# A change to a kernel

A Trainium2 kernel in Tile. Each change is traced through the code before it is run; then its result is given, and at the end why.

## The inputs

From the reference program:

~~~python
D_MODEL = 1024
BATCH = 1
SEQ = 512
DEPTH = 2
GRID_W = 64
CTX_LEN = 256
N_MIXERS = 2
NORM_EPS = 1e-6
FFN_HIDDEN = -(-8 * D_MODEL // (3 * 256)) * 256
LRU_WIDTH = D_MODEL
LRU_BLOCK = 256
LRU_BLOCKS = LRU_WIDTH // LRU_BLOCK
CONV_W = 4
CONV_LEFT = 1
RG_C = 8.0
MLA_HEADS = 8
Q_LORA = 384
KV_LORA = 256
QK_NOPE = 128
QK_ROPE = 64
V_HEAD = 128
SM_SCALE = (QK_NOPE + QK_ROPE) ** -0.5
Q_BLOCK = 128
ROPE_THETA = 10000.0
kernel_name = 'hybrid_rglru_mla_prefix_dit'
_drawn_inputs = setup_inputs
def setup_inputs(seed: int = 0) -> dict:
    key = jax.random.key(seed)
    ks = jax.random.split(key, 24)
    f32 = jnp.float32
    n_lru = (DEPTH + 1) // 2
    n_mla = DEPTH // 2
    r = LRU_WIDTH
    def nrm(k, shape, fan_in):
        return jax.random.normal(k, shape, f32) * fan_in ** -0.5
    def gain(k, shape):
        return 1.0 + 0.05 * jax.random.normal(k, shape, f32)
    a0 = jax.random.uniform(ks[14], (n_lru, 2, r), f32, 0.9, 0.999)
    s = a0 ** (1.0 / RG_C)
    lam = jnp.log(s) - jnp.log1p(-s)
    return {
        'x': jax.random.normal(ks[0], (BATCH, SEQ, D_MODEL), f32),
        'c': jax.random.normal(ks[1], (BATCH, D_MODEL), f32),
        'ctx': jax.random.normal(ks[2], (BATCH, CTX_LEN, D_MODEL), f32),
        'c_ctx': jax.random.normal(ks[3], (D_MODEL,), f32),
        'ada_w': nrm(ks[4], (DEPTH, D_MODEL, 6 * D_MODEL), D_MODEL),
        'ada_b': 0.01 * jax.random.normal(ks[5], (DEPTH, 6 * D_MODEL), f32),
        'norm_mix_g': gain(ks[6], (DEPTH, D_MODEL)),
        'norm_ffn_g': gain(ks[7], (DEPTH, D_MODEL)),
        'ffn_w_in': nrm(ks[8], (DEPTH, D_MODEL, 2 * FFN_HIDDEN), D_MODEL),
        'ffn_w_out': nrm(ks[9], (DEPTH, FFN_HIDDEN, D_MODEL), FFN_HIDDEN),
        'lru_w_in': nrm(ks[10], (n_lru, D_MODEL, 2 * r), D_MODEL),
        'lru_conv_w': nrm(ks[11], (n_lru, CONV_W, r), CONV_W),
        'lru_conv_b': 0.01 * jax.random.normal(ks[12], (n_lru, r), f32),
        'lru_gate_w': nrm(ks[13], (n_lru, 2, 2, LRU_BLOCKS, LRU_BLOCK, LRU_BLOCK), LRU_BLOCK),
        'lru_gate_b': 0.01 * jax.random.normal(ks[15], (n_lru, 2, 2, r), f32),
        'lru_lambda': lam,
        'lru_w_out': nrm(ks[16], (n_lru, r, D_MODEL), r),
        'mla_w_in': nrm(ks[17], (n_mla, D_MODEL, Q_LORA + KV_LORA + QK_ROPE), D_MODEL),
        'mla_q_norm_g': gain(ks[18], (n_mla, Q_LORA)),
        'mla_kv_norm_g': gain(ks[19], (n_mla, KV_LORA)),
        'mla_w_uq': nrm(ks[20], (n_mla, Q_LORA, MLA_HEADS * (QK_NOPE + QK_ROPE)), Q_LORA),
        'mla_w_ukv': nrm(ks[21], (n_mla, KV_LORA, MLA_HEADS * (QK_NOPE + V_HEAD)), KV_LORA),
        'mla_w_o': nrm(ks[22], (n_mla, MLA_HEADS * V_HEAD, D_MODEL), MLA_HEADS * V_HEAD),
        'final_norm_g': gain(ks[23], (D_MODEL,)),
    }
def setup_inputs(seed=0):
    import zlib
    import numpy as np
    out = dict(_drawn_inputs(seed))
    spreads = {}
    factors = {'norm_ffn_g': 2.865,
     'lru_conv_b': 2.921,
     'lru_gate_b': 8.0,
     'mla_q_norm_g': 8.0,
     'mla_kv_norm_g': 8.0}
    for name, (base, spread) in spreads.items():
        noise = np.random.default_rng([zlib.crc32(name.encode()), seed]).standard_normal(out[name].shape)
        drawn = base * np.exp(spread * noise) if base else spread * noise
        out[name] = jnp.asarray(drawn.astype(out[name].dtype))
    for name, factor in factors.items():
        out[name] = (out[name] * factor).astype(out[name].dtype)
    return out
~~~

## The kernel

This version passes the check below. Parts that the changes do not touch are left out, as marked.

~~~python
import math
from contextlib import ExitStack
import concourse.bass as bass
import concourse.tile as tile
from concourse import mybir
from concourse.masks import make_identity
from concourse._compat import with_exitstack
F32 = mybir.dt.float32
F32R = mybir.dt.float32r
AF = mybir.ActivationFunctionType
ALU = mybir.AluOpType
AX = mybir.AxisListType
P = 128
D = 1024
KT = D // P
SEQ = 512
CTX = 256
T = SEQ + CTX
NT = T // P
HID = 2816
EPS = 1e-6
HEADS = 8
NOPE = 128
ROPE = 64
SM_SCALE = (NOPE + ROPE) ** -0.5
LAT = slice(0, SEQ)
CTXS = slice(SEQ, T)
PARTS = (LAT, CTXS)
NB_W = 4
NB_RAW = 2
NB_ADA = 2
class Stream:
    def __init__(self, nc, raw_pool, w_pool):
        self.nc, self.raw_pool, self.w_pool = nc, raw_pool, w_pool
        self.loads, self.units = [], []
        self.loaded = self.split = self.base = 0
        self.raw, self.tiles, self.freed, self.pending = {}, {}, set(), []
    def load(self, cols, emit):
        self.loads.append([cols, emit, 0])
        return len(self.loads) - 1
    def unit(self, load, n, pieces):
        self.units.append((load, n, pieces))
        self.loads[load][2] += 1
        return len(self.units) - 1
    def fill(self):
        while self.loaded < len(self.loads) and self.loaded < min(self.raw, default=self.loaded) + NB_RAW:
            cols, emit, _ = self.loads[self.loaded]
            t = self.raw_pool.tile([P, 2048], F32, name=f"raw{self.loaded}", tag="raw")
            emit(t)
            self.raw[self.loaded] = t
            self.loaded += 1
    def advance(self, limit=1 << 30):
        nc = self.nc
        self.flush()
        while self.split < min(len(self.units), self.base + NB_W, limit):
# ... lines 56 to 58 left out
            hi = self.w_pool.tile([P, 1024], F32R, name=f"wh{i}", tag="wh")
            lo = self.w_pool.tile([P, 1024], F32R, name=f"wl{i}", tag="wl")
# ... lines 61 to 67 left out
    def _low(self, i):
        load, n, pieces = self.units[i]
        raw, (hi, lo) = self.raw[load], self.tiles[i]
        for dst, src in pieces:
            self.nc.vector.tensor_tensor(dst(lo), src(raw), dst(hi).bitcast(F32), op=ALU.subtract)
        self.loads[load][2] -= 1
        if self.loads[load][2] == 0:
            del self.raw[load]
            self.fill()
    def flush(self):
        while self.pending:
            self._low(self.pending.pop(0))
    def get(self, i):
        if i in self.pending:
            self.flush()
        return self.tiles[i]
    def done(self, i):
        self.freed.add(i)
        while self.base in self.freed:
            self.freed.discard(self.base)
            del self.tiles[self.base]
            self.base += 1
        self.advance()
HOOK = None
@with_exitstack
def kernel_body(ctx, tc, x, c, ctx_in, c_ctx, ada_w, ada_b, norm_mix_g, norm_ffn_g, ffn_w_in,
# ... lines 94 to 98 left out
    def hook(name, ap):
        if HOOK is not None:
            HOOK(nc, name, ap)
    const = ctx.enter_context(tc.tile_pool(name="const", bufs=1))
    raw_pool = ctx.enter_context(tc.tile_pool(name="raw", bufs=NB_RAW))
    w_pool = ctx.enter_context(tc.tile_pool(name="w", bufs=NB_W))
    big = ctx.enter_context(tc.tile_pool(name="big", bufs=1))
    tmp = ctx.enter_context(tc.tile_pool(name="tmp", bufs=2))
    hstack, adastack = ExitStack(), ExitStack()
    hpool = hstack.enter_context(tc.tile_pool(name="h0", bufs=1, side="right"))
    hh = hpool.tile([P, KT, T], F32R, name="hh0")
    hl = hpool.tile([P, KT, T], F32R, name="hl0")
    ada_pool = adastack.enter_context(tc.tile_pool(name="ada", bufs=NB_ADA, side="right"))
    psm = ctx.enter_context(tc.tile_pool(name="psm", bufs=3, space=bass.MemoryType.PSUM))
    psa = ctx.enter_context(tc.tile_pool(name="psa", bufs=1, space=bass.MemoryType.PSUM))
    psx = ctx.enter_context(tc.tile_pool(name="psx", bufs=1, space=bass.MemoryType.PSUM))
    def ps_main(name):
        return psm.tile([P, 1024], F32, name=name, tag="main")
    def ps_aux(name):
        return psx.tile([P, 512], F32, name=name, tag="aux")
    ident = const.tile([P, P], F32, name="ident")
    make_identity(nc, ident)
    ones = const.tile([P, P], F32, name="ones")
# ... lines 122 to 124 left out
    xpool = xload.enter_context(tc.tile_pool(name="xload", bufs=1))
    rows_c = xpool.tile([16, P], F32, name="rows_c")
    rows_b = xpool.tile([P, P], F32, name="rows_b")
    rows_d = xpool.tile([101, P], F32, name="rows_d")
    nc.scalar.dma_start(rows_c[0:8, :], c.rearrange("o (k p) -> (o k) p", p=P))
    nc.scalar.dma_start(rows_c[8:16, :], c_ctx.rearrange("(k p) -> k p", p=P))
    xtok = xpool.tile([P, NT, D], F32, name="xtok")
# ... lines 132 to 135 left out
    NQ, QK = 4, 2
    ada0_tiles = {}
    def ada0_load(q):
        for kq in range(KT // QK):
            t = xpool.tile([P, QK, 2, 256], F32, name=f"ada0_{q}_{kq}", tag="ada0", bufs=8)
            for ch in range(2):
                c0 = ch * D + q * 256
                nc.sync.dma_start(t[:, :, ch, :], ada_w[0, kq * QK * P:(kq + 1) * QK * P, c0:c0 + 256]
                                  .rearrange("(k p) n -> p k n", p=P))
            ada0_tiles[q, kq] = t
# ... lines 146 to 148 left out
    def ada_fill():
        while ada_state["loaded"] < len(adas) and ada_state["loaded"] < ada_state["used"] + NB_ADA:
            i = ada_state["loaded"]
            l, ch, k = adas[i]
            t = ada_pool.tile([P, 1024], F32, name=f"ada{i}", tag="ada")
            nc.gpsimd.dma_start(t, ada_w[l, k * P:(k + 1) * P, ch * D:(ch + 1) * D])
            ada_tiles[i] = t
            ada_state["loaded"] += 1
# ... lines 157 to 159 left out
    for lo_, hi_, src in (
        (0, 8, final_norm_g.rearrange("(r p) -> r p", p=P)),
        (8, 40, lru_conv_w.rearrange("o w (r p) -> (o w r) p", p=P)),
        (40, 48, lru_conv_b.rearrange("o (r p) -> (o r) p", p=P)),
        (48, 80, lru_gate_b.rearrange("o d g (r p) -> (o d g r) p", p=P)),
        (80, 96, lru_lambda.rearrange("o d (r p) -> (o d r) p", p=P)),
# ... lines 166 to 170 left out
    def flat(t):
        return t[:, :]
    def std_units(w, col0, ncols, row0=0, kt=KT, ucols=P):
        ln = st.load(kt * ncols, lambda t: nc.sync.dma_start(
            t[:, :kt * ncols].rearrange("p (k n) -> p k n", k=kt),
            w[row0:row0 + kt * P, col0:col0 + ncols].rearrange("(k p) n -> p k n", p=P)))
        ids = []
        for u in range(ncols // ucols):
            dst = lambda t: t[:, :kt * ucols].rearrange("p (k n) -> p k n", k=kt)
            src = lambda t, u=u: t[:, :kt * ncols].rearrange("p (k n) -> p k n", k=kt)[
                :, :, u * ucols:(u + 1) * ucols]
            ids.append(st.unit(ln, kt * ucols, [(dst, src)]))
        return ids
    u_units, gate_units = [None] * 4, [[None] * 2 for _ in range(4)]
    g_units, lo_units = [[None] * 2 for _ in range(4)], [[None] * 2 for _ in range(4)]
    def lru_out_unit(n, half):
        return std_units(lru_w_out[0], half * 512, 512, row0=n * 256, kt=2, ucols=512)[0]
    def lru_gate_unit(n, d):
        def emit(t):
            for g in range(2):
                nc.sync.dma_start(t[:, g * 512:(g + 1) * 512].rearrange("p (k n) -> p k n", k=2),
                                  lru_gate_w[0, d, g, n].rearrange("(k p) n -> p k n", p=P))
        return st.unit(st.load(1024, emit), 1024, [(flat, lambda t: t[:, :1024])])
    STEPS = (
# ... lines 195 to 218 left out
    HPH = (8, 8, 6)
# ... lines 220 to 268 left out
    def wo_units(half):
        ids = []
        for q in range(2):
            ids += std_units(mla_w_o[0], q * 512, 512, row0=half * 512, kt=4, ucols=256)
        return ids
    add_mla()
    add_ffn(1)
    cols_b = const.tile([P, P], F32, name="cols_b")
    cols_d = const.tile([P, 101], F32, name="cols_d")
    csil = const.tile([P, KT, 32], F32, name="csil")
    dve.memset(csil, 0.0)
    srow = xpool.tile([16, P], F32, name="srow")
# ... lines 281 to 285 left out
    mod = const.tile([P, 2, 6, 2, KT], F32, name="mod")
    gm = const.tile([P, 4, 2, KT], F32, name="gm")
# ... lines 288 to 293 left out
    def ada0_step(q, kq):
        if kq == 0:
            ada_ps["q"] = psa.tile([P, 512], F32, name=f"psada0{q}", tag="ada")
        ps = ada_ps["q"]
        t = ada0_tiles.pop((q, kq)).rearrange("p k c n -> p k (c n)")
        for k2 in range(QK):
            k = kq * QK + k2
            for j in range(4):
                pe.matmul(ps[32 * j:32 * j + 32, :P], csil[:, k, :], t[:, k2, j * P:(j + 1) * P],
                          start=k == 0, stop=k == KT - 1)
    def ada0_evac(q):
        sb = tmp.tile([P, 256], F32, name=f"ada0sb{q}", tag="adasb", bufs=1)
        act.activation(sb[:, :P], ada_ps["q"][:, :P], AF.Copy)
        px = ps_aux(f"ada0x{q}")
        pe.transpose(px[:, :P], sb[:, :P], ident)
        pv = px[:, :P].rearrange("p (h j r) -> p h j r", h=2, j=2)
        for v in range(2):
            for ch in range(2):
                dve.tensor_tensor(mod[:, 0, ch, v, 2 * q:2 * q + 2], pv[:, ch, :, v],
                                  adab(0, ch)[:, 2 * q:2 * q + 2], op=ALU.add)
            dve.scalar_tensor_tensor(gm[:, 0, v, 2 * q:2 * q + 2], mod[:, 0, 1, v, 2 * q:2 * q + 2], 1.0,
                                     gcol(0)[:, 2 * q:2 * q + 2], op0=ALU.add, op1=ALU.mult)
    def ada_evac():
        if ada_state["evac"] is None:
            return
        i, l, ch, sb = ada_state["evac"]
        ada_state["evac"] = None
# ... lines 321 to 324 left out
        for v in range(2):
            dve.tensor_tensor(mod[:, l, ch, v, :].rearrange("p (j c) -> p j c", j=4), pv[:, :, :, v],
                              adab(l, ch).rearrange("p (j c) -> p j c", j=4), op=ALU.add)
        if ch in (1, 4):
            w = l + (2 if ch == 4 else 0)
            for v in range(2):
                dve.scalar_tensor_tensor(gm[:, w, v, :], mod[:, l, ch, v, :], 1.0, gcol(w),
                                         op0=ALU.add, op1=ALU.mult)
    def ada_step(n=1):
        for _ in range(n):
            ada_evac()
            i = ada_state["used"]
            if i >= len(adas):
                return
            ada_fill()
            l, ch, k = adas[i]
            if k == 0:
                ada_ps[0] = psa.tile([P, 512], F32, name=f"psada{i}", tag="ada")
            ps = ada_ps[0]
            t = ada_tiles.pop(i)
            for j in range(4):
                pe.matmul(ps[32 * j:32 * j + 32, :256], csil[:, k, :], t[:, j * 256:(j + 1) * 256],
# ... lines 347 to 349 left out
            if k == KT - 1:
                sb = tmp.tile([P, 256], F32, name=f"adasb{i}", tag="adasb", bufs=1)
                act.activation(sb, ps[:, :256], AF.Copy)
                ada_state["evac"] = (i, l, ch, sb)
    def ada_until(l, ch):
        n = (l * 6 + ch - 1) * KT - ada_state["used"]
        if n > 0:
            ada_step(n)
        if n >= 0:
            ada_evac()
    xT = big.tile([P, KT, T], F32, name="xT")
    ss6 = const.tile([P, NT], F32, name="ss6")
    junk = hh.rearrange("p k t -> p (k t)")
    for t in range(NT):
        act.activation(junk[:, t * D:(t + 1) * D], xtok[:, t, :], AF.Square, accum_out=ss6[:, t:t + 1])
    for rows, n, cols in ((rows_b, 128, cols_b), (rows_d, 101, cols_d)):
        pt = ps_aux(f"pt_{n}")
# ... lines 367 to 370 left out
    CTXG, LATG = (1, CTXS), (0, LAT)
    HALF0, HALF1 = (0, slice(0, 256)), (0, slice(256, SEQ))
    rst = const.tile([P, NT], F32, name="rst")
    acc = big.tile([P, T], F32, name="acc")
    def tiles_of(s):
        return range(s.start // P, s.stop // P)
    def rstd(ss, dst, n):
        dve.tensor_scalar(dst, ss, 1.0 / n, EPS, op0=ALU.mult, op1=ALU.add)
        act.activation(dst, dst, AF.Sqrt)
        dve.reciprocal(dst, dst)
    def col_rstd(sq, s, n, name):
        px = ps_aux(f"cst_{name}")
        r = tiles_of(s)
        for i, t in enumerate(r):
            pe.matmul(px[:, i:i + 1], sq[:, t * P:(t + 1) * P], ones[:, 0:1], start=True, stop=True)
        rstd(px[:, :len(r)], rst[:, r[0]:r[-1] + 1], n)
    def bcast(s, name, R, off):
        for i, t in enumerate(tiles_of(s)):
            dg = tmp.tile([P, P], F32, name=f"dg_{name}{t}", tag="dg")
            dve.tensor_scalar(dg, ident, rst[:, t:t + 1], None, op0=ALU.mult)
            pe.matmul(R[:, off + i * P:off + (i + 1) * P], ones, dg, start=True, stop=True)
    def norm_tile(k, w, l, ch, R, roff, group, hh, hl):
        v, s = group
        n = s.stop - s.start
        t = tmp.tile([P, T], F32, name=f"nt{w}_{k}_{s.start}", tag="nt")
        dve.scalar_tensor_tensor(t[:, :n], xT[:, k, s], gm[:, w, v, k:k + 1], R[:, roff:roff + n],
                                 op0=ALU.mult, op1=ALU.mult)
        act.activation(hh[:, k, s], t[:, :n], AF.Identity, bias=mod[:, l, ch, v, k:k + 1])
        return lambda: dve.scalar_tensor_tensor(
            hl[:, k, s], t[:, :n], mod[:, l, ch, v, k:k + 1], hh[:, k, s].bitcast(F32),
            op0=ALU.add, op1=ALU.subtract)
    class Norm:
        def __init__(self, w, l, ch, group, hh, hl, name):
            self.a = (w, l, ch)
            self.group, self.h, self.name = group, (hh, hl), name
        def stats(self):
            flush_acc()
            col_rstd(acc, self.group[1], D, self.name)
        def spread(self):
            self.R = ps_aux(f"R_{self.name}")
            bcast(self.group[1], self.name, self.R, 0)
        def tiles(self, k0, k1):
            low = None
            for k in range(k0, k1):
                nxt = norm_tile(k, *self.a, self.R, 0, self.group, *self.h)
                if low:
                    low()
                low = nxt
            if low:
                low()
    def boundary(last_group, na):
        n = len(last_group)
        i0, i1 = (0, 1) if n == 4 else (n // 4, n // 2)
        per = -(-KT // (n - i1 - 1)) if n - i1 > 1 else KT
# ... lines 425 to 436 left out
    def entry(units, na, nb):
        hh, hl = na.h
        def mm(j, k, g):
            u, ps, off, _ = units[j]
            wh, wl = st.get(u)
            mm3(ps, wk(wh, k), wk(wl, k), hh[:, k], hl[:, k], [g[1]], k == 0, k == KT - 1, off)
        ja = [j for j in range(len(units)) if units[j][3]]
        for n, j in enumerate(ja):
            for k in range(KT):
# ... lines 446 to 451 left out
        for k in range(KT + 1):
            if k < KT:
                low[k] = norm_tile(k, *nb.a, nb.R, 0, nb.group, hh, hl)
            if k:
                low[k - 1]()
                for j in range(len(units)):
                    mm(j, k - 1, nb.group)
    accs = []
    def flush_acc():
        while accs:
            accs.pop(0)()
    def residual(m, ps, l, ch, group, stat):
        v, s = group
        dve.scalar_tensor_tensor(xT[:, m, s], ps[:, s], mod[:, l, ch, v, m:m + 1], xT[:, m, s],
                                 op0=ALU.mult, op1=ALU.add)
        flush_acc()
        if stat:
            if m == 0:
                act.activation(acc[:, s], xT[:, m, s], AF.Square)
            else:
                sq = tmp.tile([P, T], F32, name=f"sq{l}{ch}{m}{s.start}", tag="nt")
                act.activation(sq[:, s], xT[:, m, s], AF.Square)
                accs.append(lambda: dve.tensor_tensor(acc[:, s], acc[:, s], sq[:, s], op=ALU.add))
    def mm3(ps, wh, wl, xh, xl, parts, first, last, off=0):
        for i, (a, b) in enumerate(((wh, xh), (wh, xl), (wl, xh))):
            for s in parts:
                pe.matmul(ps[:, off + s.start:off + s.stop], a, b[:, s],
                          start=first and i == 0, stop=last and i == 2)
    def wk(t, k, n=P):
        return t[:, k * n:(k + 1) * n]
    def prod(ps, unit, xh, xl, parts, kt=KT, off=0, at=None):
        wh, wl = st.get(unit)
        for k in range(kt):
            if at and k in at:
                at[k]()
            mm3(ps, wk(wh, k), wk(wl, k), xh[:, k], xl[:, k], parts, k == 0, k == kt - 1, off)
    SL = [LAT, CTXS]
    def xtr(k):
        ps = ps_main(f"xtr{k}")
        for t in range(NT):
            pe.transpose(ps[:, t * P:(t + 1) * P], xtok[:, t, k * P:(k + 1) * P], ident)
        if k % 2:
            act.activation(xT[:, k, :], ps[:, :T], AF.Copy)
        else:
            dve.tensor_copy(xT[:, k, :], ps[:, :T])
# ... lines 497 to 500 left out
    R0 = ps_main("R0")
    bcast(slice(0, T), "m0", R0, 0)
    Rs = acc
    act.activation(Rs, R0[:, :T], AF.Copy)
    for k in range(5, KT):
        xtr(k)
    p0 = [ps_main(f"p0_{i}") for i in range(3)]
    first3 = [u_units[0][0], u_units[0][1], g_units[0][0]]
    NKQ = KT // QK
    def first_mm(k, i):
        wh, wl = st.get(first3[i])
        mm3(p0[i], wk(wh, k), wk(wl, k), hh[:, k], hl[:, k], SL, k == 0, k == KT - 1)
    for kq in range(NKQ):
        ada0_step(0, kq)
# ... lines 515 to 517 left out
    for q in range(NQ):
        for k in (2 * q, 2 * q + 1):
            lows = [norm_tile(k, 0, 0, 0, Rs, g[1].start, g, hh, hl) for g in (LATG, CTXG)]
            for low in lows:
                low()
# ... lines 523 to 536 left out
    sp = const.tile([P, 16], F32, name="sp")
    lam = cols_d[:, 80:96]
    t1 = const.tile([P, 16], F32, name="t1")
    t2 = const.tile([P, 16], F32, name="t2")
    t3 = const.tile([P, 16], F32, name="t3")
    dve.tensor_scalar(t1, lam, -1.0, None, op0=ALU.mult)
    dve.tensor_tensor(t2, lam, t1, op=ALU.min)
    act.activation(t2, t2, AF.Exp)
    dve.tensor_scalar(t3, t2, 2.0, None, op0=ALU.add)
    dve.reciprocal(t3, t3)
    dve.tensor_tensor(t2, t2, t3, op=ALU.mult)
    dve.tensor_tensor(t3, t2, t2, op=ALU.mult)
    dve.tensor_scalar(sp, t3, 1.0 / 17, 1.0 / 15, op0=ALU.mult, op1=ALU.add)
    for kk in (13, 11, 9, 7, 5, 3, 1):
        dve.tensor_tensor(sp, sp, t3, op=ALU.mult)
        dve.tensor_scalar(sp, sp, 1.0 / kk, None, op0=ALU.add)
    dve.tensor_tensor(sp, sp, t2, op=ALU.mult)
    dve.tensor_scalar(t1, t1, 0.0, None, op0=ALU.max)
    dve.scalar_tensor_tensor(sp, sp, 2.0, t1, op0=ALU.mult, op1=ALU.add)
    m4 = const.tile([P, 16], F32, name="m4")
    p4 = const.tile([P, 16], F32, name="p4")
    m8 = const.tile([P, 16], F32, name="m8")
# ... lines 559 to 561 left out
    gbh = const.tile([P, 32], F32, name="gbh")
# ... lines 563 to 566 left out
    lp = lru.enter_context(tc.tile_pool(name="lru", bufs=1))
    lt = lambda nm, tag, bufs, dt=F32, sh=T: lp.tile([P, sh] if isinstance(sh, int) else sh, dt,
                                                     name=nm, tag=tag, bufs=bufs)
    def conv(k, ps, uh, ul, kk):
        y = lt(f"yc{k}", "yc", 2)
        act.activation(y, ps[:, :T], AF.Identity, scale=convw(1, k), bias=convb(k))
        for a, b in ((0, SEQ), (SEQ, T)):
            for tap, o in ((0, -1), (2, 1), (3, 2)):
                s0, s1 = max(a, a - o), min(b, b - o)
                dve.scalar_tensor_tensor(y[:, s0:s1], ps[:, s0 + o:s1 + o], convw(tap, k), y[:, s0:s1],
                                         op0=ALU.mult, op1=ALU.add)
        act.activation(uh[:, kk, :], y, AF.Copy)
        dve.tensor_tensor(ul[:, kk, :], y, uh[:, kk, :].bitcast(F32), op=ALU.subtract)
        return y
    def lru_out(n, m, mt, group, stat=False):
        wh, wl = st.get(lo_units[n][m // 4])
        ps = ps_main(f"lo{n}_{m}")
        groups = (LATG, CTXG) if group is None else (group,)
        for k in range(2):
            o = k * 512 + (m % 4) * P
            mm3(ps, wh[:, o:o + P], wl[:, o:o + P], mt[0][:, k], mt[1][:, k],
                [g[1] for g in groups], k == 0, k == 1)
        for g in groups:
            residual(m, ps, 0, 2, g, stat)
    gs = {}
    def gates1(n, d, kk, uh, ul):
        wh, wl = st.get(gate_units[n][d])
        gs["t", d, kk] = tt = []
        for g in range(2):
# ... lines 596 to 600 left out
            gi = (d * 2 + g) * 8 + 2 * n + kk
            act.activation(th, ps[:, :T], AF.Tanh, scale=0.5, bias=gbh[:, gi:gi + 1])
            tt.append(th)
        if kk == 1:
            st.done(gate_units[n][d])
    def gates2(n, d, kk, y):
        tr, ti = gs["t", d, kk]
        ci = d * 8 + 2 * n + kk
        cs = slice(ci, ci + 1)
        a = tmp.tile([P, T], F32, name=f"a{n}{d}{kk}", tag="nt")
        b = lt(f"b{n}{d}{kk}", "b", 3)
        gs["ab", d, kk] = (a, b)
        act.activation(b, tr, AF.Exp, scale=m8[:, cs], bias=m8[:, cs])
        act.activation(a, tr, AF.Exp, scale=m4[:, cs], bias=m4[:, cs])
        act.activation(tr, tr, AF.Tanh, scale=p4[:, cs], bias=p4[:, cs])
        dve.scalar_tensor_tensor(ti, ti, 1.0, y, op0=ALU.add, op1=ALU.mult)
        dve.scalar_tensor_tensor(b, b, 1.0, tr, op0=ALU.add, op1=ALU.mult)
    def gates3(n, d, kk):
        a, b = gs["ab", d, kk]
        ti = gs["t", d, kk][1]
        act.activation(b, b, AF.Sqrt, scale=0.25)
        dve.tensor_tensor(b, b, ti, op=ALU.mult)
        if d == 0:
            dve.tensor_tensor_scan(b[:, CTXS], a[:, CTXS], b[:, CTXS], 0.0, op0=ALU.mult, op1=ALU.add)
            dve.tensor_tensor_scan(b[:, LAT], a[:, LAT], b[:, LAT], b[:, T - 1:T],
                                   op0=ALU.mult, op1=ALU.add)
        else:
            dve.tensor_tensor_scan(b[:, ::-1], a[:, ::-1], b[:, ::-1], 0.0, op0=ALU.mult, op1=ALU.add)
            f = gs["ab", 0, kk][1]
            dve.tensor_tensor(f, f, b, op=ALU.add)
            dve.tensor_tensor(gel[n, kk], f, gel[n, kk], op=ALU.mult)
    gel = {}
    def gelu_of(n, kk, ps):
        ge = lt(f"gel{n}_{kk}", "gel", 4)
        act.activation(ge, ps[:, :T], AF.Gelu_apprx_tanh)
        gel[n, kk] = ge
        st.done(g_units[n][kk])
        ada_step()
    def g_unit(n, kk):
        ps = ps_main(f"g{n}_{kk}")
        prod(ps, g_units[n][kk], hh, hl, SL)
        gelu_of(n, kk, ps)
    def out_part(n, half, part, mt):
        ada_until(0, 2)
        for m in range(half * 4 + part * 2, half * 4 + part * 2 + 2):
            lru_out(n, m, mt, None)
        if part == 1:
            st.done(lo_units[n][half])
            ada_step()
    prev = None
    for n in range(4):
# ... lines 652 to 656 left out
        for kk in range(2):
            if n == 0:
                ps = p0[kk]
            else:
                ps = ps_main(f"u{n}_{kk}")
                prod(ps, u_units[n][kk], hh, hl, SL)
            yc.append(conv(2 * n + kk, ps, uh, ul, kk))
            st.done(u_units[n][kk])
            if n:
# ... lines 666 to 681 left out
        for kk in range(2):
            act.activation(mt[0][:, kk, :], gel[n, kk], AF.Copy)
            dve.tensor_tensor(mt[1][:, kk, :], gel[n, kk], mt[0][:, kk, :].bitcast(F32), op=ALU.subtract)
        prev = mt
    ada_until(0, 4)
    for m in range(KT):
        lru_out(3, m, mt, CTXG, True)
    na = Norm(2, 0, 3, CTXG, hh, hl, "f0a")
    nb = Norm(2, 0, 3, LATG, hh, hl, "f0b")
    def last_lru(m):
        lru_out(3, m, mt, LATG, True)
        if m % 4 == 3:
            st.done(lo_units[3][m // 4])
# ... lines 695 to 697 left out
    def ffn(l, na, nb, nxt):
        ga, gb = na.group, nb.group
        sl = [LAT, CTXS] if l == 0 else [LAT]
        n = T if l == 0 else SEQ
        hh, hl = na.h
        with ExitStack() as es:
            fp = es.enter_context(tc.tile_pool(name=f"ffn{l}", bufs=1))
            def pair_ps(nm):
                if l == 0:
                    return ps_main(nm + "g"), ps_main(nm + "u"), 0
                t = ps_main(nm)
                return t, t, SEQ
            for ph, (ins, outs) in enumerate(ffn_units[l]):
                nh = len(ins)
                ah = fp.tile([P, 8, T], F32R, name=f"ah{l}{ph}", tag="ah")
                al = fp.tile([P, 8, T], F32R, name=f"al{l}{ph}", tag="al")
                made = {}
                if ph == 0:
                    u = []
                    for j in range(2):
                        made[j] = [None, None, 0]
                        for i in range(2):
# ... lines 720 to 727 left out
                            made[j][i], made[j][2] = ps, off
                            u.append((ins[j][i], ps, off, True))
                    entry(u, na, nb)
                for j, (gu, uu) in enumerate(ins):
                    pg, pu, off = made.get(j, (None, None, 0))
                    if pg is None:
                        pg, pu, off = pair_ps(f"f{l}{ph}{j}")
                        prod(pg, gu, hh, hl, sl)
                        ada_step()
                        prod(pu, uu, hh, hl, sl, off=off)
                    elif pu is None:
                        pu = ps_main(f"f{l}{j}1")
                        prod(pu, uu, hh, hl, sl)
                    sg = fp.tile([P, T], F32, name=f"sg{l}{ph}{j}", tag="sg", bufs=2)
                    act.activation(sg[:, :n], pg[:, :n], AF.Silu)
                    dve.tensor_tensor(sg[:, :n], sg[:, :n], pu[:, off:off + n], op=ALU.mult)
                    act.activation(ah[:, j, :n], sg[:, :n], AF.Copy)
                    dve.tensor_tensor(al[:, j, :n], sg[:, :n], ah[:, j, :n].bitcast(F32), op=ALU.subtract)
                    st.done(gu)
                    st.done(uu)
                    ada_step()
                if ph == 0:
                    ada_until(l, 5)
                lastp = ph == len(ffn_units[l]) - 1
                def out_tile(m, groups, done):
                    ps = ps_main(f"fo{l}{ph}{m}")
                    prod(ps, outs[m], ah, al, [g[1] for g in groups], kt=nh)
                    for g in groups:
                        residual(m, ps, l, 5, g, lastp)
                    if done:
                        st.done(outs[m])
                        ada_step()
                both = (gb, ga) if l == 0 else (LATG,)
                for m in range(4 if lastp else KT):
                    out_tile(m, both, True)
                if lastp:
                    if l == 0:
                        ada_until(1, 5)
                    for m in range(4, KT):
                        out_tile(m, (ga,), False)
                    boundary([lambda m=m: out_tile(m, (gb,), True) for m in range(4, KT)], nxt)
    na1 = Norm(1, 1, 0, CTXG, hh, hl, "m1a")
    nb1 = Norm(1, 1, 0, LATG, hh, hl, "m1b")
    ffn(0, na, nb, na1)
    adastack.close()
    hook("x_l0", xT)
    def mla_mix():
        es = ExitStack()
        mp = es.enter_context(tc.tile_pool(name="mla", bufs=1))
        cosb = mp.tile([P, SEQ], F32, name="cosb")
        sinb = mp.tile([P, SEQ], F32, name="sinb")
        nc.scalar.dma_start(cosb, rope_cos)
        nc.scalar.dma_start(sinb, rope_sin)
        kvh = mp.tile([P, 2, T], F32R, name="kvh")
        kvl = mp.tile([P, 2, T], F32R, name="kvl")
        cqh = mp.tile([P, 3, SEQ], F32R, name="cqh")
        cql = mp.tile([P, 3, SEQ], F32R, name="cql")
        ka = mp.tile([P, T], F32R, name="ka")
        kb = mp.tile([P, T], F32R, name="kb")
        es1 = ExitStack()
        m1 = es1.enter_context(tc.tile_pool(name="mla1", bufs=1))
        ckv = m1.tile([P, 2, T], F32, name="ckv")
        cq = m1.tile([P, 3, SEQ], F32, name="cq")
        akv = m1.tile([P, T], F32, name="akv")
        aq = m1.tile([P, SEQ], F32, name="aq")
        def evac_sq(dst, ps, n, accd, first):
            act.activation(dst, ps[:, :n], AF.Copy)
            if first:
                act.activation(accd, ps[:, :n], AF.Square)
            else:
                sq = tmp.tile([P, T], F32, name=f"sqm{n}", tag="nt")
                act.activation(sq[:, :n], ps[:, :n], AF.Square)
                dve.tensor_tensor(accd, accd, sq[:, :n], op=ALU.add)
        def norm_lat(src, accd, dh, dl, kt, n, g0, name, Rp):
            for k in range(kt):
                t = tmp.tile([P, T], F32, name=f"nl{name}{k}", tag="nt")
                dve.scalar_tensor_tensor(t[:, :n], src[:, k, :], cols_d[:, g0 + k:g0 + k + 1], Rp[:, :n],
                                         op0=ALU.mult, op1=ALU.mult)
                act.activation(dh[:, k, :], t[:, :n], AF.Copy)
                dve.tensor_tensor(dl[:, k, :], t[:, :n], dh[:, k, :].bitcast(F32), op=ALU.subtract)
        pA, pB, pC = ps_main("ckv1"), ps_main("ckv0"), ps_main("cq2")
        entry([(mla["ckv1"], pA, 0, True), (mla["ckv0"], pB, 0, True), (mla["cq"][2], pC, 0, False)],
              na1, nb1)
        evac_sq(ckv[:, 1, :], pA, T, akv, True)
        evac_sq(ckv[:, 0, :], pB, T, akv, False)
        st.done(mla["ckv1"])
        st.done(mla["ckv0"])
        swap = [(i + 16) % 32 for i in range(32)]
        def rope(xs, sh):
            dve.stream_shuffle(sh, xs, swap)
            dve.tensor_tensor(sh, sh, sinb, op=ALU.mult)
            dve.tensor_tensor(xs, xs, cosb, op=ALU.mult)
            dve.tensor_tensor(xs, xs, sh, op=ALU.add)
        def cq_unit(k, at):
            ps = ps_main(f"cq{k}")
            prod(ps, mla["cq"][k], hh, hl, [LAT], at=at)
            evac_sq(cq[:, k, :], ps, SEQ, aq, False)
            st.done(mla["cq"][k])
        def kv_norm():
            Rkv = ps_main("Rkv")
            bcast(slice(0, T), "kv", Rkv, 0)
            norm_lat(ckv, akv, kvh, kvl, 2, T, 99, "kv", Rkv)
        def cq_norm():
            Rq = ps_aux("Rq")
            bcast(LAT, "cq", Rq, 0)
            norm_lat(cq, aq, cqh, cql, 3, SEQ, 96, "cq", Rq)
        evac_sq(cq[:, 2, :], pC, SEQ, aq, True)
        st.done(mla["cq"][2])
        cq_unit(0, {6: lambda: col_rstd(akv, slice(0, T), 256, "kv")})
        cq_unit(1, {4: kv_norm})
        ps = ps_main("kr")
        prod(ps, mla["kr"], hh, hl, SL, at={2: lambda: col_rstd(aq, LAT, 384, "cq"), 6: cq_norm})
        kro = m1.tile([P, T], F32, name="kro")
        ksh = m1.tile([P, SEQ], F32, name="ksh")
        act.activation(kro, ps[:, :T], AF.Copy)
        st.done(mla["kr"])
        rope(kro[:, LAT], ksh)
        act.activation(ka, kro, AF.Copy)
        dve.tensor_tensor(kb, kro, ka.bitcast(F32), op=ALU.subtract)
        hstack.close()
        es1.close()
        op = es.enter_context(tc.tile_pool(name="headout", bufs=1))
        es2 = ExitStack()
        hp = es2.enter_context(tc.tile_pool(name="heads", bufs=1))
        vt = {}
        kt_ = {}
        qt = {}
        ot = {}
        def v_part(p, g):
            wh, wl = st.get(mla["ukv"][p])
            wv = lambda w, k: w.rearrange("p (k h s n) -> p k h s n", k=2, h=2, s=2)[:, k, :, 1, :]
            tiles = range(4) if g == 0 else range(4, 6)
            vt[p, g] = [hp.tile([P, len(tiles), 256], F32R, name=f"v{s}{p}{g}", tag=f"v{s}{g}",
                                bufs=2 - g) for s in "hl"]
            vh, vl = vt[p, g]
            ps = ps_main(f"v{p}{g}")
            for i, t in enumerate(tiles):
                ts = slice(t * P, (t + 1) * P)
                o = ps[:, i * 256:(i + 1) * 256]
                for k in range(2):
                    pe.matmul(o, kvh[:, k, ts], wv(wh, k), start=k == 0, stop=False)
                    pe.matmul(o, kvl[:, k, ts], wv(wh, k), start=False, stop=False)
                    pe.matmul(o, kvh[:, k, ts], wv(wl, k), start=False, stop=k == 1)
            split_ps(vh, vl, ps[:, :len(tiles) * 256].rearrange("p (t n) -> p t n", n=256))
        def split_ps(dh, dl, ps):
            act.activation(dh, ps, AF.Copy)
            dve.tensor_tensor(dl, ps, dh.bitcast(F32), op=ALU.subtract)
        def k_part(h):
            p, i = divmod(h, 2)
            wh, wl = st.get(mla["ukv"][p])
            ps = ps_main(f"k{h}")
            for k in range(2):
                o = k * 512 + i * 256
                mm3(ps, wh[:, o:o + P], wl[:, o:o + P], kvh[:, k], kvl[:, k], SL, k == 0, k == 1)
            kt_[h] = (hp.tile([P, T], F32R, name=f"kh{h}", tag="kh", bufs=2),
                      hp.tile([P, T], F32R, name=f"kl{h}", tag="kl", bufs=2))
            split_ps(*kt_[h], ps[:, :T])
            if i == 1:
                st.done(mla["ukv"][p])
        def q_part(h):
            p, i = divmod(h, 2)
            wh, wl = st.get(mla["uqn"][p])
            ps = ps_main(f"q{h}")
            for k in range(3):
                o = k * 256 + i * P
                mm3(ps, wh[:, o:o + P], wl[:, o:o + P], cqh[:, k], cql[:, k], [LAT], k == 0, k == 2)
            qt[h] = (hp.tile([P, SEQ], F32R, name=f"qh{h}", tag="qh", bufs=2),
                     hp.tile([P, SEQ], F32R, name=f"ql{h}", tag="ql", bufs=2))
            split_ps(*qt[h], ps[:, :SEQ])
            if i == 1:
                st.done(mla["uqn"][p])
        qr = {}
        def qr_part(p):
            wh, wl = st.get(mla["uqr"][p])
            ps = ps_main(f"qr{p}")
            for k in range(3):
                mm3(ps, wk(wh, k), wk(wl, k), cqh[:, k], cql[:, k], [LAT], k == 0, k == 2)
            st.done(mla["uqr"][p])
            xs = tmp.tile([P, T], F32, name=f"qx{p}", tag="nt")
            sh = tmp.tile([P, T], F32, name=f"qs{p}", tag="nt")
            act.activation(xs[:, :SEQ], ps[:, :SEQ], AF.Copy)
            rope(xs[:, :SEQ], sh[:, :SEQ])
            for i in range(2):
                h = 2 * p + i
                r = slice(64 * i, 64 * i + 64)
                q = hp.tile([P, SEQ], F32R, name=f"qa{h}", tag="qa", bufs=3)
                act.activation(q[0:64, :], xs[r, :SEQ], AF.Copy)
                qr[h] = q
                s2 = sh[r, :SEQ]
                act.activation(s2.bitcast(F32R), xs[r, :SEQ], AF.Copy)
                dve.tensor_tensor(q[64:128, :], xs[r, :SEQ], s2, op=ALU.subtract)
        KC = ((0, 384, 0), (384, 768, 512))
        small = const.tile([P, 3, 8], F32, name="small")
        def scores(h, qb, i):
            qs = slice(qb * P, (qb + 1) * P)
            (kh, kl), (qh, ql), q = kt_[h], qt[h], qr[h]
            ps = ps_main(f"s{h}{qb}")
            prs = ((qh[:, qs], kh), (qh[:, qs], kl), (ql[:, qs], kh), (q[:, qs], ka),
                   (q[0:64, qs], kb[0:64]))
            for j, (a, b) in enumerate(prs):
                for k0, k1, o in KC:
                    pe.matmul(ps[:, o:o + 384], a, b[:, k0:k1], start=j == 0, stop=j == 4)
            sv = ps.rearrange("p (b n) -> p b n", b=2)[:, :, 0:384]
            sm = small[:, 0, i % 8:i % 8 + 1]
            sr = small[:, 1, i % 8:i % 8 + 1]
            pr = hp.tile([P, 2, 384], F32, name=f"p{h}{qb}", tag="pr", bufs=2)
            dve.tensor_reduce(sm, sv, axis=AX.XY, op=ALU.max)
            dve.tensor_scalar(sm, sm, -SM_SCALE, None, op0=ALU.mult)
            act.activation(pr, sv, AF.Exp, scale=SM_SCALE, bias=sm, accum_out=sr)
            dve.reciprocal(sr, sr)
            dve.tensor_scalar(pr, pr, sr, None, op0=ALU.mult)
            return pr
        pth = {}
        def trans(h, qb, pr):
            if qb % 2 == 0:
                pth[0] = (hp.tile([P, NT, 256], F32R, name=f"pth{h}{qb}", tag="pth", bufs=1),
                          hp.tile([P, NT, 256], F32R, name=f"ptl{h}{qb}", tag="ptl", bufs=1))
            ph_, pl_ = pth[0]
            ps = ps_main(f"t{h}{qb}")
            for kb_ in range(NT):
                pe.transpose(ps[:, kb_ * P:(kb_ + 1) * P],
                             pr[:, kb_ // 3, (kb_ % 3) * P:(kb_ % 3 + 1) * P], ident)
            o = (qb % 2) * P
            pv = ps[:, :T].rearrange("p (t n) -> p t n", n=P)
            split_ps(ph_[:, :, o:o + P], pl_[:, :, o:o + P], pv)
        def pv_part(h, half, px):
            p, i = divmod(h, 2)
            ph_, pl_ = px
            ps = ps_aux(f"o{h}{half}")
            hs_ = slice(i * P, (i + 1) * P)
            for t in range(NT):
                vh, vl = vt[p, t // 4]
                for j, (a, b) in enumerate(((vh, ph_), (vh, pl_), (vl, ph_))):
                    pe.matmul(ps[:, :256], a[:, t % 4, hs_], b[:, t, :], start=t == 0 and j == 0,
                              stop=t == NT - 1 and j == 2)
            if half == 0:
                ot[h] = (op.tile([P, SEQ], F32R, name=f"oh{h}", tag="oh", bufs=4),
                         op.tile([P, SEQ], F32R, name=f"ol{h}", tag="ol", bufs=4))
            qs = slice(half * 256, half * 256 + 256)
            split_ps(ot[h][0][:, qs], ot[h][1][:, qs], ps[:, :256])
        def wo_tile(half, m, groups, done):
            u = mla["wo"][half][m // 2]
            wh, wl = st.get(u)
            ps = ps_main(f"wo{half}{m}")
            for k in range(4):
                o = k * 256 + (m % 2) * P
                oh, ol = ot[half * 4 + k]
                mm3(ps, wh[:, o:o + P], wl[:, o:o + P], oh, ol, [g[1] for g in groups], k == 0, k == 3)
            for g in groups:
                residual(m, ps, 1, 2, g, half == 1)
            if done and m % 2:
                st.done(u)
# ... lines 980 to 985 left out
        k_part(1)
        seq = [(h, qb) for h in range(HEADS) for qb in range(4)]
        work = {}
        for h in range(2, HEADS):
            p = h // 2
            if h % 2:
                work[h - 1] = [lambda h=h: q_part(h), lambda: None, lambda h=h: k_part(h)]
            else:
                work[h - 1] = [lambda h=h: k_part(h), lambda p=p: qr_part(p), lambda h=h: q_part(h),
                               lambda p=p: v_part(p, 0)]
        late_v = {(2 * p, 1): p for p in range(1, 4)}
        prq, ptq = [], []
        for i, (h, qb) in enumerate(seq):
            prq.append((h, qb, scores(h, qb, i)))
            ws = work.get(h, [])
            if qb < len(ws):
                ws[qb]()
            if ptq:
                pv_part(*ptq.pop(0))
            if len(prq) > 1:
                hh_, qq_, pr = prq.pop(0)
                trans(hh_, qq_, pr)
                if qq_ % 2:
                    ptq.append((hh_, qq_ // 2, pth[0]))
            if (h, qb) in late_v:
                v_part(late_v[h, qb], 1)
            if (h, qb) == (4, 2):
                for m in range(KT):
                    wo_tile(0, m, (LATG,), True)
        while ptq:
            pv_part(*ptq.pop(0))
        hh_, qq_, pr = prq.pop(0)
        trans(hh_, qq_, pr)
        pv_part(hh_, 1, pth[0])
        es2.close()
        na2 = Norm(3, 1, 3, HALF0, None, None, "f1a")
        nb2 = Norm(3, 1, 3, HALF1, None, None, "f1b")
        for m in range(KT):
            wo_tile(1, m, (HALF0,), False)
        hpool = ctx.enter_context(tc.tile_pool(name="h1", bufs=1, side="right"))
        na2.h = nb2.h = (hpool.tile([P, KT, SEQ], F32R, name="hh1"), hpool.tile([P, KT, SEQ], F32R, name="hl1"))
        boundary([lambda m=m: wo_tile(1, m, (HALF1,), True) for m in range(KT)], na2)
        es.close()
        return na2, nb2
    na2, nb2 = mla_mix()
    hook("x_mla", xT)
    class Final:
        def __init__(self, group, name):
            self.s, self.name = group[1], name
        def stats(self):
            flush_acc()
            col_rstd(acc, self.s, D, self.name)
            for k in range(KT):
                dve.tensor_scalar(xT[:, k, self.s], xT[:, k, self.s], fin_g[:, k:k + 1], None, op0=ALU.mult)
        def spread(self):
            for t in tiles_of(self.s):
                ps = ps_main(f"fin{t}")
                for k in range(KT):
                    pe.transpose(ps[:, k * P:(k + 1) * P], xT[:, k, t * P:(t + 1) * P], ident)
                o = raw_pool.tile([P, 2048], F32, name=f"fo{t}", tag="raw")[:, :D]
                act.activation(o, ps, AF.Copy, scale=rst[:, t:t + 1])
                nc.sync.dma_start(out[0, t * P:(t + 1) * P, :], o)
        def tiles(self, k0, k1):
            pass
# ... lines 1050 to 1053 left out
_INS = ["x", "c", "ctx", "c_ctx", "ada_w", "ada_b", "norm_mix_g", "norm_ffn_g", "ffn_w_in", "ffn_w_out",
        "lru_w_in", "lru_conv_w", "lru_conv_b", "lru_gate_w", "lru_gate_b", "lru_lambda", "lru_w_out",
        "mla_w_in", "mla_q_norm_g", "mla_kv_norm_g", "mla_w_uq", "mla_w_ukv", "mla_w_o", "final_norm_g"]
_OUTS = [((1, 512, 1024), "float32")]
def _rope_tables():
    import numpy as np
    f = np.float32
    inv = (f(1.0) / (f(10000.0) ** (np.arange(0, 32, 2, dtype=f) / f(32)))).astype(f)
    tok = np.arange(SEQ)
    ang = [np.outer(inv, pos.astype(f)).astype(f) for pos in (tok // 64, tok % 64)]
    cos = np.concatenate([np.cos(a) for a in (ang[0], ang[0], ang[1], ang[1])]).astype(f)
    sin = np.concatenate([-np.sin(ang[0]), np.sin(ang[0]), -np.sin(ang[1]), np.sin(ang[1])]).astype(f)
    return (np.ascontiguousarray(np.concatenate([cos, cos])),
            np.ascontiguousarray(np.concatenate([sin, sin])))
def kernel(**inputs):
# ... lines 1069 to 1077 left out
    for name, a in given.items():
        arrays[f"in_{name}_dram"] = a
        args.append(nc.dram_tensor(f"in_{name}_dram", a.shape, _mybir.dt.from_np(a.dtype), kind="ExternalInput").ap())
    for i, (shape, dtype) in enumerate(_OUTS):
        dt = _mybir.dt.from_np(_np.dtype(dtype))
        args.append(nc.dram_tensor(f"out_{i}_dram", shape, dt, kind="ExternalOutput").ap())
    with _tile.TileContext(nc) as tc:
        kernel_body(tc, *args)
    r = _run(nc, [arrays], core_ids=[0])
    return r.results[0]["out_0_dram"]
~~~

## The check

Each version is built for the chip and then run in the instruction-level simulator with its race detector on. The run must end, and the outputs must be finite and agree with the reference within bounds. A version can fail by a data race, a semaphore race, a deadlock, NaN or inf, wrong values, a read of memory that it has not written, or a refusal by the build. The simulator fills memory that was never written with NaN and refuses most reads of bytes that still belong to an earlier tile. Tile gives a tile its slot at its first write; tiles of one tag take their slots in the order in which the code first writes them, while other ready work may be reordered; a deadlock over slots is found when the kernel is built. The race detector takes semaphore waits and drains, with what follows from them, as order. Queue order serves between TensorE's matmuls and transposes, except in the row-tile case below; on another engine it does not order a compute instruction's write after an earlier compute instruction's read, whatever the distance. It also counts as data races, when nothing orders them, two engines on one PSUM bank and 32-partition quadrant, reads included; two matmuls from different row tiles of one tiling mode into one bank and quadrant; and two Pool instructions in which different Q7 cores both read or both write the same 16 partitions, the cores being counted from each operand's start partition. A wait on an engine's compute instruction covers its earlier compute instructions. Most reads of SBUF or PSUM bytes last written under another tensor's name are refused, padding included.

## Change 1, to the kernel above

~~~diff
--- before.py
+++ after.py
@@ -813,11 +813,11 @@
         st.done(mla["ckv1"])
         st.done(mla["ckv0"])
         swap = [(i + 16) % 32 for i in range(32)]
-        def rope(xs, sh):
-            dve.stream_shuffle(sh, xs, swap)
-            dve.tensor_tensor(sh, sh, sinb, op=ALU.mult)
-            dve.tensor_tensor(xs, xs, cosb, op=ALU.mult)
-            dve.tensor_tensor(xs, xs, sh, op=ALU.add)
+        def rope(dst, src, sh, scale):
+            dve.stream_shuffle(sh, src, swap)
+            dve.scalar_tensor_tensor(dst, src, scale, cosb, op0=ALU.mult, op1=ALU.mult)
+            dve.scalar_tensor_tensor(sh, sh, scale, sinb, op0=ALU.mult, op1=ALU.mult)
+            dve.tensor_tensor(dst, dst, sh, op=ALU.add)
         def cq_unit(k, at):
             ps = ps_main(f"cq{k}")
             prod(ps, mla["cq"][k], hh, hl, [LAT], at=at)
@@ -839,9 +839,9 @@
         prod(ps, mla["kr"], hh, hl, SL, at={2: lambda: col_rstd(aq, LAT, 384, "cq"), 6: cq_norm})
         kro = m1.tile([P, T], F32, name="kro")
         ksh = m1.tile([P, SEQ], F32, name="ksh")
-        act.activation(kro, ps[:, :T], AF.Copy)
+        act.activation(kro[:, CTXS], ps[:, CTXS], AF.Copy)
+        rope(kro[:, LAT], ps[:, LAT], ksh, 1.0)
         st.done(mla["kr"])
-        rope(kro[:, LAT], ksh)
         act.activation(ka, kro, AF.Copy)
         dve.tensor_tensor(kb, kro, ka.bitcast(F32), op=ALU.subtract)
         hstack.close()
@@ -891,9 +891,11 @@
             for k in range(3):
                 o = k * 256 + i * P
                 mm3(ps, wh[:, o:o + P], wl[:, o:o + P], cqh[:, k], cql[:, k], [LAT], k == 0, k == 2)
-            qt[h] = (hp.tile([P, SEQ], F32R, name=f"qh{h}", tag="qh", bufs=2),
-                     hp.tile([P, SEQ], F32R, name=f"ql{h}", tag="ql", bufs=2))
-            split_ps(*qt[h], ps[:, :SEQ])
+            q = [hp.tile([P, SEQ], F32R, name=f"q{c}{h}", tag=f"q{c}", bufs=2) for c in "hl"]
+            qt[h] = q
+            act.activation(q[0], ps[:, :SEQ], AF.Copy, scale=SM_SCALE)
+            dve.scalar_tensor_tensor(q[1], ps[:, :SEQ], SM_SCALE, q[0].bitcast(F32),
+                                     op0=ALU.mult, op1=ALU.subtract)
             if i == 1:
                 st.done(mla["uqn"][p])
         qr = {}
@@ -903,27 +905,23 @@
             for k in range(3):
                 mm3(ps, wk(wh, k), wk(wl, k), cqh[:, k], cql[:, k], [LAT], k == 0, k == 2)
             st.done(mla["uqr"][p])
-            xs = tmp.tile([P, T], F32, name=f"qx{p}", tag="nt")
-            sh = tmp.tile([P, T], F32, name=f"qs{p}", tag="nt")
-            act.activation(xs[:, :SEQ], ps[:, :SEQ], AF.Copy)
-            rope(xs[:, :SEQ], sh[:, :SEQ])
+            xs = tmp.tile([P, T], F32, name=f"qx{p}", tag="nt")[:, :SEQ]
+            sh = tmp.tile([P, T], F32, name=f"qs{p}", tag="nt")[:, :SEQ]
+            rope(xs, ps[:, :SEQ], sh, SM_SCALE)
             for i in range(2):
                 h = 2 * p + i
-                r = slice(64 * i, 64 * i + 64)
+                r, o = slice(64 * i, 64 * i + 64), slice(64 - 64 * i, 128 - 64 * i)
                 q = hp.tile([P, SEQ], F32R, name=f"qa{h}", tag="qa", bufs=3)
-                act.activation(q[0:64, :], xs[r, :SEQ], AF.Copy)
-                qr[h] = q
-                s2 = sh[r, :SEQ]
-                act.activation(s2.bitcast(F32R), xs[r, :SEQ], AF.Copy)
-                dve.tensor_tensor(q[64:128, :], xs[r, :SEQ], s2, op=ALU.subtract)
+                act.activation(q[r, :], xs[r, :], AF.Copy)
+                dve.tensor_tensor(q[o, :], xs[r, :], q[r, :].bitcast(F32), op=ALU.subtract)
+                qr[h] = (q, r)
         KC = ((0, 384, 0), (384, 768, 512))
         small = const.tile([P, 3, 8], F32, name="small")
         def scores(h, qb, i):
             qs = slice(qb * P, (qb + 1) * P)
-            (kh, kl), (qh, ql), q = kt_[h], qt[h], qr[h]
+            (kh, kl), (qh, ql), (q, r) = kt_[h], qt[h], qr[h]
             ps = ps_main(f"s{h}{qb}")
-            prs = ((qh[:, qs], kh), (qh[:, qs], kl), (ql[:, qs], kh), (q[:, qs], ka),
-                   (q[0:64, qs], kb[0:64]))
+            prs = ((qh[:, qs], kh), (qh[:, qs], kl), (ql[:, qs], kh), (q[:, qs], ka), (q[r, qs], kb[r]))
             for j, (a, b) in enumerate(prs):
                 for k0, k1, o in KC:
                     pe.matmul(ps[:, o:o + 384], a, b[:, k0:k1], start=j == 0, stop=j == 4)
@@ -931,12 +929,10 @@
             sm = small[:, 0, i % 8:i % 8 + 1]
             sr = small[:, 1, i % 8:i % 8 + 1]
             pr = hp.tile([P, 2, 384], F32, name=f"p{h}{qb}", tag="pr", bufs=2)
-            dve.tensor_reduce(sm, sv, axis=AX.XY, op=ALU.max)
-            dve.tensor_scalar(sm, sm, -SM_SCALE, None, op0=ALU.mult)
-            act.activation(pr, sv, AF.Exp, scale=SM_SCALE, bias=sm, accum_out=sr)
+            dve.tensor_reduce(sm, sv, axis=AX.XY, op=ALU.max, negate=True)
+            act.activation(pr, sv, AF.Exp, bias=sm, accum_out=sr)
             dve.reciprocal(sr, sr)
-            dve.tensor_scalar(pr, pr, sr, None, op0=ALU.mult)
-            return pr
+            return pr, lambda: act.activation(pr, pr, AF.Copy, scale=sr)
         pth = {}
         def trans(h, qb, pr):
             if qb % 2 == 0:
@@ -996,27 +992,26 @@
         late_v = {(2 * p, 1): p for p in range(1, 4)}
         prq, ptq = [], []
         for i, (h, qb) in enumerate(seq):
-            prq.append((h, qb, scores(h, qb, i)))
+            pr, normalise = scores(h, qb, i)
+            if ptq:
+                pv_part(*ptq.pop(0))
+            if prq:
+                h_, q_, pr_ = prq.pop(0)
+                trans(h_, q_, pr_)
+                if q_ % 2:
+                    ptq.append((h_, q_ // 2, pth[0]))
+            normalise()
+            prq.append((h, qb, pr))
             ws = work.get(h, [])
             if qb < len(ws):
                 ws[qb]()
-            if ptq:
-                pv_part(*ptq.pop(0))
-            if len(prq) > 1:
-                hh_, qq_, pr = prq.pop(0)
-                trans(hh_, qq_, pr)
-                if qq_ % 2:
-                    ptq.append((hh_, qq_ // 2, pth[0]))
             if (h, qb) in late_v:
                 v_part(late_v[h, qb], 1)
-            if (h, qb) == (4, 2):
+            if (h, qb) == (4, 3):
                 for m in range(KT):
                     wo_tile(0, m, (LATG,), True)
-        while ptq:
-            pv_part(*ptq.pop(0))
-        hh_, qq_, pr = prq.pop(0)
-        trans(hh_, qq_, pr)
-        pv_part(hh_, 1, pth[0])
+        trans(*prq.pop(0))
+        pv_part(HEADS - 1, 1, pth[0])
         es2.close()
         na2 = Norm(3, 1, 3, HALF0, None, None, "f1a")
         nb2 = Norm(3, 1, 3, HALF1, None, None, "f1b")
~~~

### Trace

1. Hunks in order.
 - `rope` takes `dst, src, sh, scale`; it shuffles from `src` and multiplies by `scale` through `scalar_tensor_tensor`.
 - `kr`: `kro[:, CTXS]` comes from ACT, and `kro[:, LAT]` from `rope` reading PSUM. `st.done(mla["kr"])` moves after `rope`.
 - `q_part`: SM_SCALE is folded into tags `qh`, `ql`.
 - `qr_part`: the ACT evacuation is dropped and `rope` reads PSUM. The high half goes to rows `r`, the low half to rows `o`; `qr[h]` is a pair.
 - `scores`: last product `(q[r, qs], kb[r])`; `negate=True`; no scale in Exp; normalisation becomes a deferred ACT Copy.
 - Main loop: pv, trans, normalise, then work. `wo_tile(0, ...)` moves from (4,2) to (4,3). The tail is shortened.

2. `rope` operands. `dve.stream_shuffle(sh, src, swap)` has one PSUM input and an SBUF fp32 output. `scalar_tensor_tensor(dst, src, scale, cosb, ...)` has PSUM `src` and SBUF `cosb`. The Trainium skill (PSUM) allows VectorE to read PSUM in any dtype, with at most one tensor input from PSUM per instruction; every call has one. It does not single out the shuffle, so a small residue remains there. Arithmetic: dst = src·s·cos + shuffle(src)·s·sin, the old result times s. `sh` is written before its in-place use.

3. `kr` PSUM. `ps` has 1024 fp32, two banks; LAT is columns 0–511 in bank 0, CTXS 512–767 in bank 1. ACT reads bank 1 and VectorE bank 0. The two writes to `kro` cover columns 0–511 and 512–767 on all 128 partitions, so `act.activation(ka, kro, AF.Copy)` reads written bytes. The moved `st.done` only delays the weight release. Closed.

4. `q_part`. hi = round(ps·s) in F32R; lo = ps·s − hi, with in0 in PSUM and in1 in SBUF. The names evaluate to `qh{h}` and `ql{h}` with bufs=2, as before. `k_part(h)` and `q_part(h)` run during head h−1, so tiles h−1 and h are live and h−2 is finished. Closed.

5. `qr_part` slots. `xs` and `sh` share tag `nt`, bufs 2. `sh` is now written first and `xs` second; each takes one slot, and neither first write waits for the other's release. Tag `qa` has bufs=3: at (2p−1, 1) the live tiles are 2p−1 and the new 2p, 2p+1; tile 2p−2 was last read by scores(2p−2, 3). It fits.

6. `qr_part` partitions. i=0: r = 0:64, o = 64:128. i=1: r = 64:128, o = 0:64. ACT writes `q[r, :]` from `xs[r, :]`. VectorE reads `xs[r, :]` and `q[r, :]`, both starting at the same quadrant, and writes `q[o, :]`. All 128 rows are written before `scores` uses `q[:, qs]`.

7. Does swapping halves for odd heads change the product? `q[:, qs]` against `ka` gives hi·ka[r] + lo·ka[o]. The old form multiplied hi by ka[0:64] and lo by ka[64:128], so its compensation term means anything only if the two halves of `ka` hold the same key. The columns of `mla["kr"]` are set in `add_mla`, left out. The printed evidence agrees: the product fills 128 rows, the tables are `np.concatenate([cos, cos])`, and `kb` is subtracted over all rows. On that reading `kb[r]` is the right low part.

8. Row tiles. The last product of an odd head contracts 64 rows starting at 64. `q[r]` and `kb[r]` start at the same partition, as the Trainium skill (TensorE) requires of a row tile. Could a row-0 tile of the same mode write the same bank unordered? Within one `ps` all four earlier products are 128-row, another tiling mode, and the two K=64 matmuls (`k0` = 0 and 384) are in the same row tile and in different banks. Another head's `ps` in that slot comes after the reduce and Exp have read the older one, which a semaphore orders. Closed.

9. `scores`. q·k now carries SM_SCALE in both the nope and rope parts. With the result negated, sm = −max, Exp(sv + sm) equals the old exponent, and the row sum goes to `sr`. Whether `negate` applies to the result is a builder meaning not printed; the name on a reduce and the following bias use agree. The ACT Copy takes `scale=sr`, a [P,1] pointer; the skill (ScalarE) lists scale as immediate or pointer. `sr` is column i%8, read in the same trip.

10. Does `trans` see normalised data? Trip i runs scores(i), pv, trans(i−1), then normalise(i). `pr` of i−1 was normalised in trip i−1, before its transposes. First trip: `prq` empty, so only normalise. Tag `pr` holds i and i−1 in two slots. `pth`, bufs=1: the odd trans appends, and the next trip runs `pv_part` before the even `trans` opens a new tile.

11. Late V. `v_part(p, 1)`, bufs 1, runs in trip (2p,1). The last reader of the older tile, pv_part(2p−1, 1), follows trans(2p−1,3) in trip (2p,0) and so is popped at the start of trip (2p,1), earlier in code. Closed.

12. `wo` moved to (4,3). trans(4,1) runs in trip (4,2), so pv_part(4,0) opens trip (4,3) and creates `oh4`/`ol4`, tag bufs=4, while `oh0`..`oh3` still await the `wo_tile` reads, now later in code. Is that a cycle? The write to `oh4` waits for `oh0`, which waits for all eight `wo_tile(0, m)`. Those need `oh0..3`, `wo` weights and tag `main`; none needs `oh4`.

13. Things between them in code: the o40 matmuls go to `aux`, free once o31 was split; they read `pth`. trans(4,2) needs a new `pth`, freed by those matmuls rather than by their evacuation. Its `main` slot is emptied by split_ps into `pth`. normalise(4,3) needs only `pr` and `sr`. Then wo00..wo07 take `main` slots emptied by VectorE residuals with `stat` False, which touch `xT` and `mod`. `aux` stays held by o40, and no wo tile uses it.

14. Weights: `wo` reads come through `st.get`; the splits in `advance` are partly left out, but their printed tags `raw`, `wh`, `wl` do not depend on `oh4`. k_part(5) stays at (4,2), before wo, so the consumption order of units is unchanged. First writes per tag remain in code order: `oh4` is the next `oh`, and `main` goes t42, wo00 and on. Since other ready work may be scheduled past the waiting ACT write, the wait resolves. It costs delay and leaves some build risk.

15. Tail. At (7,3) pv_part(7,0) is popped and trans(7,2) is even, so `ptq` ends empty. `trans(*prq.pop(0))` is (7,3), and pv_part(7, 1) reads `pth[0]` opened by (7,2). Every half is produced once.

16. Weighing: no certain fault was found. The riskiest new access is the write of `oh4` ahead of the `wo_tile(0, ...)` reads; it is closed because those reads depend only on `oh0..3`, weights and `main`. Behind it come the shuffle from PSUM and `negate`. The forecast is a pass, with a slot deadlock as the leading alternative.

Verdict before the run: it passes the check (chance of passing: 77 in 100).

### Result

The version deadlocked.

~~~text
DeadlockException: Deadlock detected!
Tile raw75_8995 (needed by I-8996, InstDMACopy from kernel.py::255) is waiting for a slot of tag 'raw' of pool 'raw' (bufs=2); all of that tag's slots are held by raw73_8474, raw74_8910.
Tile oh4_8950 (needed by I-8952, InstActivation from kernel.py::873) is waiting for a slot of tag 'oh' of pool 'headout' (bufs=4); all of that tag's slots are held by oh0_8068, oh1_8272, oh2_8510, oh3_8712.
Tile wo02_9000 (needed by I-9001, InstMatmult from kernel.py::478) is waiting for a slot of tag 'main' of pool 'psm' (bufs=3); all of that tag's slots are held by t42_8956, wo00_8966, wo01_8980.
If the tiles on a line above must be live at the same time, raise bufs= for their tag or give some of them another tag.
  line 1079, in kernel: with _tile.TileContext(nc) as tc:
~~~

## Trying a fix

Steps 12 to 14 saw this order but wrongly closed it. `oh4_8950` waits at I-8952, the `split_ps` of `pv_part(4, 0)`; the four `oh` slots hold `oh0` to `oh3`, whose last readers are the eight `wo_tile(0, m)`. The line `(h, qb) == (4, 3)` puts these after that pop, since `trans(4, 1)` runs in trip (4,2). ACT stands at `oh4`, so the later split that empties `t42_8956` likely cannot pass it. `wo00` and `wo01` fill the other `main` slots, and `wo02_9000` gets none; the remaining readers of `oh0` to `oh3` never run. `raw75_8995` waits likewise behind `raw73` and `raw74`. A repair must put all eight readers before the write of `oh4`. Trip (4,2) does: `pv_part(3, 1)` ran in (4,1). A fifth `oh` buffer would need space not shown.

~~~diff
--- before.py
+++ after.py
@@ -1008,5 +1008,5 @@
             if (h, qb) in late_v:
                 v_part(late_v[h, qb], 1)
-            if (h, qb) == (4, 3):
+            if (h, qb) == (4, 2):
                 for m in range(KT):
                     wo_tile(0, m, (LATG,), True)
~~~

All `wo_tile(0, m)` now precede the first write of `oh4`, and `oh0` to `oh3` are complete by then, so the slots free in order. `k_part(5)` still comes before them and the weight units keep their order. The remaining risks are a fault that the deadlock hid: the result of `negate=True`, the shuffle that reads PSUM, or the 64-row product at partition 64. Each reads as sound, so a pass is likely. Chance of passing: 86 in 100.

The patched version passed the check.

The run confirms the order: with the eight `wo_tile(0, m)` in trip (4,2), the build ends and the outputs agree; the patched version was not run on a chip. The patch cures the fault and gives up the move to (4,3) alone. That a repair "must" put all eight readers before the write was too strict: a reader behind it does no harm if it can finish without anything that the waiting write holds up. Which engine holds which instruction stays a likely reading. Calling the eight at the head of trip (4,3), before `pv_part`, would also put the readers first; that was not run.

## Why change 1 failed

A tile takes its slot at its first write, and the build looks for a deadlock over slots, as the stated check says. So the readers that must free a full tag have to be able to finish without anything that the waiting write holds up. Before the change the guard was `(4, 2)`: all eight tiles preceded `pv_part(4, 0)` in code, and no reader stood behind the write that needed its slot.

On a chip. The build stops while the instructions are being ordered, so no program exists and nothing reaches a chip.

The trace in hindsight. Steps 12 to 14 found the right write and the right readers, then closed the question wrongly. Step 12 said "none needs `oh4`", which follows data only. Step 13 named the emptying of `main` by `split_ps` and by "VectorE residuals", but did not ask what precedes those instructions on ACT and VectorE. Step 14 then relied on "other ready work may be scheduled past the waiting ACT write", and its "the wait resolves" is false. Step 16 repeated the error in "it is closed because those reads depend only on `oh0..3`, weights and `main`": `main` is what they could not get. Step 14 also cleared the `raw`, `wh` and `wl` tags by data alone, while the message lists a `raw` tile among the waiting ones.

The printed code showed the count. Eight `wo_tile` outputs and `t42` share `bufs=3`, so `wo02` cannot start until an earlier one is evacuated. In code order, the `oh4` and `ol4` writes come before every one of those evacuations.

Step 16 ranked this deadlock as the main alternative, but still forecast a pass. Step 14's build risk is the reported fault; the patched version lacks it, and the shuffle from PSUM and `negate`, which step 16 ranked next, passed the check.

To carry over. When a change moves the last readers of a full tag's tiles after the next tile's first write, count whether those readers also need slots that are emptied by instructions later on the waiting engines. Do not close the question on reordering that is only allowed.
